# A change to a kernel

A Trainium2 kernel in Tile. Each change is traced through the code before it is run; then its result is given, and at the end why.

## The inputs

From the reference program:

~~~python
D_MODEL = 1024
BATCH = 1
SEQ = 1024
DEPTH = 2
N_META = 16
D_MIX = 1024
FOURIER_HEADS = 4
FOURIER_HEAD_DIM = 64
D_FOURIER = FOURIER_HEADS * FOURIER_HEAD_DIM
POOL_WINDOWS = (2, 4, 8, 16)
N_POOL_GROUPS = 4
POOL_GROUP_DIM = 64
D_POOL = N_POOL_GROUPS * POOL_GROUP_DIM
MLA_HEADS = 4
QK_NOPE_DIM = 128
QK_ROPE_DIM = 64
V_HEAD_DIM = 128
D_ATTN = MLA_HEADS * V_HEAD_DIM
Q_LORA_RANK = 384
KV_LORA_RANK = 256
ROPE_THETA = 10000.0
QUERY_BLOCK = 128
NORM_EPS = 1e-6
IN_SIZES = (D_FOURIER, D_FOURIER, D_POOL, D_POOL, Q_LORA_RANK, KV_LORA_RANK, QK_ROPE_DIM, D_ATTN)
D_IN = 2 * D_FOURIER + 2 * D_POOL + Q_LORA_RANK + KV_LORA_RANK + QK_ROPE_DIM + D_ATTN
kernel_name = "hymba_fnet_pool_mla_encoder"
_drawn_inputs = setup_inputs
def setup_inputs(seed: int = 0) -> dict:
    key = jax.random.key(seed)
    ks = jax.random.split(key, 13)
    f32 = jnp.float32
    nrm = lambda k, shape, fan: jax.random.normal(k, shape, f32) * (fan ** -0.5)
    return {
        "x": jax.random.normal(ks[0], (BATCH, SEQ, D_MODEL), f32),
        "meta_tokens": jax.random.normal(ks[1], (N_META, D_MODEL), f32),
        "norm_w": 1.0 + 0.02 * jax.random.normal(ks[2], (DEPTH, D_MODEL), f32),
        "w_in": nrm(ks[3], (DEPTH, D_MODEL, D_IN), D_MODEL),
        "fourier_w": nrm(ks[4], (DEPTH, FOURIER_HEADS, FOURIER_HEAD_DIM, FOURIER_HEAD_DIM), FOURIER_HEAD_DIM),
        "pool_w": nrm(ks[5], (DEPTH, N_POOL_GROUPS, POOL_GROUP_DIM, POOL_GROUP_DIM), POOL_GROUP_DIM),
        "pool_scale": 1.0 + 0.02 * jax.random.normal(ks[6], (DEPTH, D_POOL), f32),
        "q_norm_w": 1.0 + 0.02 * jax.random.normal(ks[7], (DEPTH, Q_LORA_RANK), f32),
        "w_uq": nrm(ks[8], (DEPTH, Q_LORA_RANK, MLA_HEADS * (QK_NOPE_DIM + QK_ROPE_DIM)), Q_LORA_RANK),
        "kv_norm_w": 1.0 + 0.02 * jax.random.normal(ks[9], (DEPTH, KV_LORA_RANK), f32),
        "w_ukv": nrm(ks[10], (DEPTH, KV_LORA_RANK, MLA_HEADS * (QK_NOPE_DIM + V_HEAD_DIM)), KV_LORA_RANK),
        "w_out": nrm(ks[11], (DEPTH, D_MIX, D_MODEL), D_MIX),
        "final_norm_w": 1.0 + 0.02 * jax.random.normal(ks[12], (D_MODEL,), f32),
    }
def setup_inputs(seed=0):
    import zlib
    import numpy as np
    out = dict(_drawn_inputs(seed))
    spreads = {}
    factors = {'norm_w': 4.224,
     'pool_scale': 7.785,
     'q_norm_w': 8.0,
     'kv_norm_w': 8.0,
     'final_norm_w': 2.888}
    for name, (base, spread) in spreads.items():
        noise = np.random.default_rng([zlib.crc32(name.encode()), seed]).standard_normal(out[name].shape)
        drawn = base * np.exp(spread * noise) if base else spread * noise
        out[name] = __import__('jax').numpy.asarray(drawn.astype(out[name].dtype))
    for name, factor in factors.items():
        out[name] = (out[name] * factor).astype(out[name].dtype)
    return out
~~~

## The kernel

This version passes the check below. Parts that the changes do not touch are left out, as marked.

~~~python
import math
from contextlib import ExitStack
import concourse.bass as bass
import concourse.tile as tile
from concourse import mybir
from concourse.masks import make_identity
from concourse._compat import with_exitstack
F32 = mybir.dt.float32
F32R = mybir.dt.float32r
AF = mybir.ActivationFunctionType
ALU = mybir.AluOpType
AX = mybir.AxisListType
P = 128
L = 1040
META = 16
DEPTH = 2
D = 1024
KC = D // P
HEADS = 4
EPS = 1e-6
SCALE = 192.0 ** -0.5
NF = 262
COL = dict(f=0, fg=256, p=512, pg=768, cq=1024, ckv=1408, kr=1664, ag=1728)
FULL = [(0, 348), (348, 348), (696, 344)]
REAL = [(0, 512), (512, 512)]
V_NORM, V_PS, V_Q, V_KV, V_FIN = 0, 16, 20, 26, 30
NVEC = 38
def fp(ap):
    return ap.bitcast(F32)
@with_exitstack
def hymba_encoder(ctx: ExitStack, tc: tile.TileContext, ht, win, wkr, vecs, fw, pw, wuq, wuk, wuv,
                  wout, cos_t, sin_t, dft_t, feat_t, fix_t, out):
    nc = tc.nc
    ctr = [0]
    def nm(s):
        ctr[0] += 1
        return f"{s}_{ctr[0]}"
    const = ctx.enter_context(tc.tile_pool(name="const", bufs=1))
    sl_pool = ctx.enter_context(tc.tile_pool(name="slabs", bufs=NSLAB))
    w_pool = ctx.enter_context(tc.tile_pool(name="weights", bufs=7))
    k2_pool = ctx.enter_context(tc.tile_pool(name="mid", bufs=NMID))
    sm_pool = ctx.enter_context(tc.tile_pool(name="small", bufs=4))
    psum = ctx.enter_context(tc.tile_pool(name="psum", bufs=6, space=bass.MemoryType.PSUM))
    dram = ctx.enter_context(tc.tile_pool(name="scratch", bufs=1, space=bass.MemoryType.DRAM))
    def slab(name, dt=F32, shape=(P, 1056)):
        return sl_pool.tile(list(shape), dt, tag="slab", name=nm(name))
    def mid(name, shape, dt=F32R):
        return k2_pool.tile(list(shape), dt, tag="mid", name=nm(name))
    def small(name, shape, bufs=4):
        return sm_pool.tile(list(shape), F32, tag=name, name=nm(name), bufs=bufs)
    def bank(tag="mm"):
        return psum.tile([P, 512], F32, tag=tag, name=nm(tag), bufs=NMM if tag == "mm" else 8 - NMM)
    def mm(o, a, b, first, last):
        nc.tensor.matmul(o, a, b, start=first, stop=last)
    def mm3(o, wh, wl, xh, xl, first, last):
        mm(o, wh, xh, first, False)
        mm(o, wh, xl, False, False)
        mm(o, wl, xh, False, last)
    def hilo(hi, lo, src):
        nc.scalar.copy(hi, src)
        nc.vector.tensor_tensor(lo, src, fp(hi), ALU.subtract)
    ident = const.tile([P, P], F32, name="ident")
    make_identity(nc, ident)
    ones = const.tile([P, P], F32R, name="ones")
    nc.gpsimd.memset(fp(ones), 1.0)
    vec = const.tile([P, NVEC], F32, name="vec")
    fix = const.tile([P, 2, 16], F32, name="fix")
    def col(base, i):
        return vec[:, base + i:base + i + 1]
    jobs = []
    for l in range(DEPTH):
        for name in ("ckv", "kr", "p", "pg", "f", "fg", "ag", "cq"):
            if name == "kr":
                for hf in range(2):
                    jobs.append(("kr", wkr[l, :, 4 * hf:4 * hf + 4, :], 4, 64))
                continue
            halves = [(t, hf) for t in range({"ag": 4, "cq": 3}.get(name, 2)) for hf in range(2)]
            if l == 0 and name == "ckv":
                halves = [(0, 0), (1, 0), (0, 1), (1, 1)]
            for t, hf in halves:
                jobs.append(("w", win[l, TILE_OF[name] + t, :, 4 * hf:4 * hf + 4, :], 4, 128))
        for h in range(HEADS):
            jobs.append(("w", wuk[l, h], 2, 128))
        for o in range(KC):
            jobs.append(("w", wout[l, o, :, 0:4, :], 4, 128))
        for t in (4, 5):
            jobs.append(("w", wuq[l, t], 3, 128))
        for k in range(2):
            jobs.append(("w", wuv[l, k].unsqueeze(1), 1, 512))
        for t in range(4):
            jobs.append(("w", wuq[l, t], 3, 128))
        for o in range(KC):
            jobs.append(("pair", wout[l, o, :, 4:8, :], 4, 128))
    raw, split = {}, {}
    pos = [0, 0, 0]
    def w_load(upto):
        while pos[0] < min(upto, len(jobs)):
            kind, src, k, m = jobs[pos[0]]
            t = w_pool.tile([P, k, m], F32, tag="raw", name=nm("wraw"), bufs=3)
            nc.sync.dma_start(t, src)
            raw[pos[0]] = t
            pos[0] += 1
    def w_split(upto):
        while pos[1] < min(upto, len(jobs)):
            i = pos[1]
            kind, src, k, m = jobs[i]
            r = raw.pop(i)
            if kind == "kr":
                t = w_pool.tile([P, k, 2 * m], F32R, tag="whl", name=nm("whl"))
                hilo(t[:, :, 0:m], t[:, :, m:2 * m], r)
                split[i] = (t, None)
            elif kind == "pair":
                t = slab("wp", F32R, (P, 2, k, m))
                hilo(t[:, 0], t[:, 1], r)
                split[i] = (t[:, 0], t[:, 1])
            else:
                hi = w_pool.tile([P, k, m], F32R, tag="whl", name=nm("whi"))
                lo = w_pool.tile([P, k, m], F32R, tag="whl", name=nm("wlo"))
                hilo(hi, lo, r)
                split[i] = (hi, lo)
            pos[1] += 1
    def w_get():
        i = pos[2]
        ahead = i + 1
        while ahead < min(i + 3, len(jobs)) and jobs[ahead][0] != "pair":
            ahead += 1
        w_load(ahead)
        w_split(ahead)
        w_load(ahead + 2)
        pos[2] += 1
        return split.pop(i)
    def inv_rms(ssq, n, count, eps_row=None, alloc=None, mul=1.0):
        alloc = alloc or slab
        v, y, t = alloc("v"), alloc("y"), alloc("nt")
        if n > 512:
            sh, sl = alloc("sh", F32R), alloc("sl", F32R)
            hilo(sh[:, :n], sl[:, :n], ssq[:, :n])
        for c0, m in (FULL if n == L else REAL if n == L - META else [(0, n)]):
            b = bank("t")
            if n > 512:
                mm(b[:, :m], ones, sh[:, c0:c0 + m], True, False)
                mm(b[:, :m], ones, sl[:, c0:c0 + m], False, True)
            else:
                mm(b[:, :m], fp(ones), ssq[:, c0:c0 + m], True, True)
            if eps_row is None:
                nc.vector.tensor_scalar(v[:, c0:c0 + m], b[:, :m], 1.0 / count, EPS, ALU.mult, ALU.add)
            else:
                nc.vector.scalar_tensor_tensor(v[:, c0:c0 + m], b[:, :m], 1.0 / count, eps_row[:, c0:c0 + m],
                                               ALU.mult, ALU.add)
        nc.scalar.activation(y[:, :n], v[:, :n], AF.Abs_reciprocal_sqrt)
        nc.scalar.activation(t[:, :n], y[:, :n], AF.Square)
        nc.vector.scalar_tensor_tensor(t[:, :n], t[:, :n], -0.5 * mul, v[:, :n], ALU.mult, ALU.mult)
        nc.vector.scalar_tensor_tensor(y[:, :n], t[:, :n], 1.5 * mul, y[:, :n], ALU.add, ALU.mult)
        return v, y
    def add_square(acc, x, n):
        q = slab("sq")
        nc.scalar.activation(q[:, :n], x[:, :n], AF.Square)
        if acc is None:
            return q
        nc.vector.tensor_tensor(acc[:, :n], acc[:, :n], q[:, :n], ALU.add)
        return acc
    def norm_in(l, k, hh, hl, h):
        w = col(V_NORM, 8 * l + k)
        nc.scalar.activation(hh, h, AF.Copy, scale=w)
        nc.vector.scalar_tensor_tensor(hl, h, w, fp(hh), ALU.mult, ALU.subtract)
    h1_d = dram.tile([KC, P, L], F32, name="h1_d")
    part_d = [dram.tile([KC, P, L], F32, name=f"part_d{l}") for l in range(DEPTH)]
    gate_d = [dram.tile([HEADS, P, L], F32, name=f"gate_d{l}") for l in range(DEPTH)]
    HH, hs, ssq = [], [], None
    nc.sync.dma_start(vec, vecs)
    w_load(1)
    for k in range(KC):
        h = slab("h")
        for c0, n in (FULL if k == 0 else [(0, L)]):
            nc.sync.dma_start(h[:, c0:c0 + n], ht[k, :, c0:c0 + n])
            if k == 0 and c0 == 0:
                w_load(2)
        hs.append(h)
        if k == 3:
            w_load(3)
    for k in range(KC):
        hh, hl = slab("hh", F32R), slab("hl", F32R)
        for c0, n in (FULL if k == 0 else [(0, L)]):
            norm_in(0, k, hh[:, c0:c0 + n], hl[:, c0:c0 + n], hs[k][:, c0:c0 + n])
        HH.append((hh, hl))
# ... lines 186 to 189 left out
    hs = []
    nc.sync.dma_start(fix, fix_t)
    for l in range(DEPTH):
        off = 0 if l == 0 else META
        NQ = L - off
        CQ = FULL if l == 0 else REAL
        h_src = ht if l == 0 else h1_d
        def in_tile(chunks, o0, evac):
            bs = [bank() for _ in chunks]
            for hf in range(2):
                hi, lo = w_get()
                for (c0, n), b in zip(chunks, bs):
                    for kk in range(4):
                        k = 4 * hf + kk
                        xh = HH[k][0][:, o0 + c0:o0 + c0 + n]
                        xl = HH[k][1][:, o0 + c0:o0 + c0 + n]
                        mm3(b[:, :n], hi[:, kk, :], lo[:, kk, :], xh, xl, k == 0, k == KC - 1)
                if hf == 0:
                    yield
            for (c0, n), b in zip(chunks, bs):
                evac(b[:, :n], c0, n)
        def run(gen):
            for _ in gen:
                pass
        def raw_tile(chunks, o0):
            z = slab("z")
            return z, in_tile(chunks, o0, lambda b, c0, n: nc.scalar.copy(z[:, c0:c0 + n], b))
        def scaled_tile(chunks, o0, shift=0, fn=None):
            z = slab("u")
            def evac(b, c0, n):
                o = z[:, shift + c0:shift + c0 + n]
                nc.vector.tensor_tensor(o, b, R[:, o0 + c0:o0 + c0 + n], ALU.mult)
                if fn is not None:
                    nc.scalar.activation(o, o, fn)
            return z, in_tile(chunks, o0, evac)
        def tile_now(pair):
            run(pair[1])
            return pair[0]
        zk = []
        if l == 0:
            zk = [slab("z"), slab("z")]
            bs = [[bank() for _ in FULL] for _ in range(2)]
            for hf in range(2):
                ws = [w_get(), w_get()]
                for kk in range(4):
                    k = 4 * hf + kk
                    for (hi, lo), bt in zip(ws, bs):
                        for (c0, n), b in zip(FULL, bt):
                            mm3(b[:, :n], hi[:, kk, :], lo[:, kk, :], HH[k][0][:, c0:c0 + n], HH[k][1][:, c0:c0 + n],
                                k == 0, k == KC - 1)
            for z, bt in zip(zk, bs):
                for (c0, n), b in zip(FULL, bt):
                    nc.scalar.copy(z[:, c0:c0 + n], b[:, :n])
            del ws, bs
            vh, R = inv_rms(ssq, L, D)
        else:
            zk.append(tile_now(raw_tile(FULL, 0)))
            vh, R = inv_rms(ssq, L, D)
            zk.append(tile_now(raw_tile(FULL, 0)))
        er = slab("er")
        nc.vector.tensor_scalar(er[:, :L], vh[:, :L], EPS, None, ALU.mult)
        s = add_square(add_square(None, zk[0], L), zk[1], L)
        del vh, ssq
        kz = slab("kz")
        ktmp = slab("ktmp")
        bs = [bank() for _ in FULL]
        for hf in range(2):
            t, _ = w_get()
            for ci, (c0, n) in enumerate(FULL):
                for kk in range(4):
                    k = 4 * hf + kk
                    b = bs[ci]
                    if k == 0:
                        mm(b[:, :n], t[:, kk, :], HH[k][0][:, c0:c0 + n], True, False)
                    mm(b[0:64, :n], t[:, kk, 0:64], HH[k][1][:, c0:c0 + n], False, False)
                    if k > 0:
                        mm(b[:, :n], t[:, kk, :], HH[k][0][:, c0:c0 + n], False, k == KC - 1)
        for (c0, n), b in zip(FULL, bs):
            nc.scalar.copy(ktmp[0:64, c0:c0 + n], b[64:128, :n])
            nc.vector.tensor_tensor(kz[0:64, c0:c0 + n], b[0:64, :n], ktmp[0:64, c0:c0 + n], ALU.add)
        nc.vector.tensor_tensor(kz[0:64, :L], kz[0:64, :L], R[0:64, :L], ALU.mult)
        ka, kb = slab("ka"), slab("kb")
        for i in range(4):
            nc.sync.dma_start(ka[32 * i:32 * i + 32, :L], kz[(i // 2) * 32:(i // 2) * 32 + 32, :L])
            nc.sync.dma_start(kb[32 * i:32 * i + 32, :L], kz[(1 - i // 2) * 32:(1 - i // 2) * 32 + 32, :L])
        cs, sn = slab("cos"), slab("sin")
        nc.sync.dma_start(cs[:, :L], cos_t)
        nc.sync.dma_start(sn[:, :L], sin_t)
        del kz, ktmp
        def normed(z, s, n, count, wbase, er_ap, mul=1.0):
            _, rr = inv_rms(s, n, count, er_ap, mul=mul)
            for i, zz in enumerate(z):
                nc.vector.scalar_tensor_tensor(zz[:, :n], zz[:, :n], col(wbase, i), rr[:, :n], ALU.mult, ALU.mult)
        def parts_of(z, n):
            res = []
            for zz in z:
                hi, lo = slab("ch", F32R), slab("cl", F32R)
                hilo(hi[:, :n], lo[:, :n], zz[:, :n])
                res.append((hi, lo))
            return res
        xp = []
        for j in range(2):
            x = tile_now(scaled_tile(FULL, 0, shift=8))
            nc.gpsimd.memset(x[:, 0:8], 0.0)
            nc.gpsimd.memset(x[:, 8 + L:16 + L], 0.0)
            xp.append(x)
            if j == 0:
                normed(zk, s, L, 256, V_KV + 2 * l, er[:, :L])
                del s
        nc.vector.tensor_tensor(ka[:, :L], ka[:, :L], cs[:, :L], ALU.mult)
        nc.vector.tensor_tensor(kb[:, :L], kb[:, :L], sn[:, :L], ALU.mult)
        nc.vector.tensor_tensor(ka[0:64, :L], ka[0:64, :L], kb[0:64, :L], ALU.subtract)
        nc.vector.tensor_tensor(ka[64:128, :L], ka[64:128, :L], kb[64:128, :L], ALU.add)
        del kb, cs, sn
        def windows(j):
            x = xp[j]
            lev = {}
            t = slab("t2")
            nc.vector.tensor_tensor(t[:, 0:1055], x[:, 0:1055], x[:, 1:1056], ALU.add)
            lev[2] = t
            w = 2
            top = 4 if j == 0 else 16
            n = 1055
            while w < top:
                rows = slice(64, 128) if 2 * w == top else slice(0, 128)
                t2 = slab("tw")
                n -= w
                nc.vector.tensor_tensor(t2[rows, 0:n], t[rows, 0:n], t[rows, w:w + n], ALU.add)
                w *= 2
                lev[w] = t2
                t = t2
            y = slab("yp")
            for half, w in enumerate((2, 4) if j == 0 else (8, 16)):
                r = slice(64 * half, 64 * half + 64)
                o = 8 - w // 2
                s_ = lev[w][r, o:o + L]
                for a, b in ((0, 0), (L - 8, 8)):
                    nc.vector.tensor_tensor(s_[:, a:a + 8], s_[:, a:a + 8], fix[r, j, b:b + 8], ALU.mult)
                nc.vector.scalar_tensor_tensor(y[r, :L], s_, 1.0 / w, x[r, 8:8 + L], ALU.mult, ALU.subtract)
            hi, lo = slab("yph", F32R), slab("ypl", F32R)
            hilo(hi[:, :L], lo[:, :L], y[:, :L])
            return hi, lo
        pwr = mid("pwr", [P, 2, P], F32)
        nc.sync.dma_start(pwr, pw[l].rearrange("j p c -> p j c"))
        pwh, pwl = mid("pwh", [P, 2, P]), mid("pwl", [P, 2, P])
        hilo(pwh, pwl, pwr)
        MIX = [None] * 4
        def split_mix(i, m):
            hi, lo = slab("mh", F32R), slab("ml", F32R)
            hilo(hi[:, :NQ], lo[:, :NQ], m[:, :NQ])
            MIX[i] = (hi, lo)
        def pool_mix(j):
            m = slab("pm")
            hi, lo = yp[j]
            for c0, n in CQ:
                b = bank()
                mm3(b[:, :n], pwh[:, j, :], pwl[:, j, :], hi[:, off + c0:off + c0 + n], lo[:, off + c0:off + c0 + n],
                    True, True)
                nc.vector.scalar_tensor_tensor(m[:, c0:c0 + n], b[:, :n], col(V_PS, 2 * l + j), PG[j][:, c0:c0 + n],
                                               ALU.mult, ALU.mult)
            split_mix(2 + j, m)
            yp[j] = PG[j] = None
        FH = []
        def fold(j):
            x = Fs[j]
            fe, fo = slab("fe"), slab("fo")
            nc.vector.tensor_tensor(fe[:, 1:521], x[:, 1:521], x[:, 1039:519:-1], ALU.add)
            nc.vector.tensor_tensor(fe[:, 0:1], x[:, 0:1], x[:, 0:1], ALU.add)
            nc.vector.tensor_tensor(fo[:, 1:521], x[:, 1:521], x[:, 1039:519:-1], ALU.subtract)
            nc.vector.memset(fo[:, 0:1], 0.0)
            a = slab("fa", shape=(P, 4, 264))
            for i, (src, op) in enumerate(((fe, ALU.add), (fe, ALU.subtract), (fo, ALU.subtract), (fo, ALU.add))):
                nc.vector.tensor_tensor(a[:, i, 0:261], src[:, 0:261], src[:, 520:259:-1], op)
            hi, lo = slab("fah", F32R, (P, 4, 264)), slab("fal", F32R, (P, 4, 264))
            hilo(hi[:, :, 0:261], lo[:, :, 0:261], a[:, :, 0:261])
            FH.append((hi, lo))
        yp, PG = [], []
        PG.append(tile_now(scaled_tile(CQ, off, fn=AF.Silu)))
        yp.append(windows(0))
        PG.append(tile_now(scaled_tile(CQ, off, fn=AF.Silu)))
        Fs = [tile_now(scaled_tile(FULL, 0))]
        yp.append(windows(1))
        del xp, x
        pool_mix(0)
        Fs.append(tile_now(scaled_tile(FULL, 0)))
        FG = [tile_now(scaled_tile(CQ, off, fn=AF.Silu))]
        pool_mix(1)
        del PG, yp
        fold(0)
        fold(1)
        del Fs
        fwr = mid("fwr", [P, 2, P], F32)
        nc.sync.dma_start(fwr, fw[l].rearrange("j p c -> p j c"))
        feat = mid("feat", [P, 2, P], F32)
        nc.sync.dma_start(feat, feat_t)
        mc = slab("mc", F32R, (P, 2, 4, P))
        b = bank("t")
        for part in range(2):
            for j in range(2):
                nc.tensor.matmul(b[:, (2 * part + j) * P:(2 * part + j + 1) * P], feat[:, part, :], fwr[:, j, :],
                                 start=True, stop=True)
        hilo(mc[:, 0], mc[:, 1], b.rearrange("p (a c) -> p a c", a=4))
        del fwr, feat
        FG.append(tile_now(scaled_tile(CQ, off, fn=AF.Silu)))
        Y = [slab("y0"), slab("y1")]
        def dft_z(ty):
            tabs, zs = [], []
            for c in range(3):
                t = mid("dt", [87, 2, NF])
                nc.gpsimd.dma_start(t, dft_t[ty, c])
                tabs.append(t)
            for c in range(3):
                b = bank("t")
                for j in range(2):
                    r = slice(87 * c, 87 * c + 87)
                    ah, al = FH[j][0][:, ty, r], FH[j][1][:, ty, r]
                    mi = 2 * (ty // 2) + j
                    mm3(b[0:87, j * P:(j + 1) * P], ah, al, mc[:, 0, mi, :], mc[:, 1, mi, :], True, True)
                z = mid("zt", [87, 2, 256])
                hilo(z[:, 0, :], z[:, 1, :], b[0:87, 0:256])
                zs.append(z)
            return tabs, zs
        def dft_y(ty, tz, cc):
            tabs, zs = tz
            odd = ty % 2
            for j in range(2):
                b = bank()
                for c in range(3):
                    zh, zl = zs[c][:, 0, j * P:(j + 1) * P], zs[c][:, 1, j * P:(j + 1) * P]
                    mm3(b[:, :NF], zh, zl, tabs[c][:, 0, :], tabs[c][:, 1, :], c == 0, c == 2)
                if ty < 2:
                    t = mid("sb", [P, NF], F32)
                    nc.scalar.copy(t, b[:, :NF])
                    cc.append(t)
                    continue
                y = Y[j]
                if odd:
                    nc.vector.tensor_tensor(y[:, 1:520:2], cc[j][:, 0:260], b[:, 0:260], ALU.subtract)
                    nc.vector.tensor_tensor(y[:, 1039:520:-2], cc[j][:, 0:260], b[:, 0:260], ALU.add)
                else:
                    nc.vector.tensor_tensor(y[:, 0:521:2], cc[j][:, 0:261], b[:, 0:261], ALU.subtract)
                    nc.vector.tensor_tensor(y[:, 1038:521:-2], cc[j][:, 1:260], b[:, 1:260], ALU.add)
        tz, cc = None, []
        seq = (0, 2, 1, 3)
        for t in range(HEADS):
            g, gen = scaled_tile(CQ, off, fn=AF.Silu)
            tz = dft_z(seq[t])
            next(gen)
            dft_y(seq[t], tz, cc)
            if seq[t] > 1:
                cc = []
            tz = None
            run(gen)
            nc.sync.dma_start(gate_d[l][t, :, :NQ], g[:, :NQ])
            del g, gen
        del FH, mc, R
        for j in range(2):
            nc.vector.tensor_tensor(FG[j][:, :NQ], FG[j][:, :NQ], Y[j][:, off:off + NQ], ALU.mult)
            split_mix(j, FG[j])
        del FG, Y
        zq, s = [], None
        for t in range(3):
            z = tile_now(raw_tile(CQ, off))
            s = add_square(s, z, NQ)
            zq.append(z)
            if t == 0:
                CK = parts_of(zk, L)
                del zk
            if t == 1:
                KRH, KRL = slab("krh", F32R), slab("krl", F32R)
                hilo(KRH[:, :L], KRL[:, :L], ka[:, :L])
                del ka
        del HH, z
        def nope(src, kc, chunks, name):
            hi, lo = slab(name + "h", F32R), slab(name + "l", F32R)
            wh, wl = w_get()
            for c0, n in chunks:
                b = bank()
                for k in range(kc):
                    mm3(b[:, :n], wh[:, k, :], wl[:, k, :], src[k][0][:, c0:c0 + n], src[k][1][:, c0:c0 + n],
                        k == 0, k == kc - 1)
                hilo(hi[:, c0:c0 + n], lo[:, c0:c0 + n], b[:, :n])
            return hi, lo
        KN = [nope(CK, 2, FULL, "kn") for _ in range(HEADS)]
        for o in range(KC):
            h = slab("hres")
            nc.sync.dma_start(h[:, :NQ], h_src[o, :, off:off + NQ])
            wh, wl = w_get()
            for c0, n in CQ:
                b = bank()
                for k in range(4):
                    mm3(b[:, :n], wh[:, k, :], wl[:, k, :], MIX[k][0][:, c0:c0 + n], MIX[k][1][:, c0:c0 + n],
                        k == 0, k == 3)
                nc.vector.tensor_tensor(h[:, c0:c0 + n], h[:, c0:c0 + n], b[:, :n], ALU.add)
            nc.sync.dma_start(part_d[l][o, :, :NQ], h[:, :NQ])
            del h
            if o == 0:
                normed(zq, s, NQ, 384, V_Q + 3 * l, er[:, off:off + NQ], SCALE)
                del s, er
            if o == 3:
                CQN = parts_of(zq, NQ)
                del zq
        del MIX
        cs, sn = slab("cos"), slab("sin")
        nc.sync.dma_start(cs[:, :NQ], cos_t[:, off:off + NQ])
        nc.sync.dma_start(sn[:, :NQ], sin_t[:, off:off + NQ])
        q1, q2 = slab("q1"), slab("q2")
        ta, tb = slab("ta"), slab("tb")
        w1, w2 = w_get(), w_get()
        for c0, n in CQ:
            r = slice(c0, c0 + n)
            b1, b2 = bank(), bank()
            for b, (wh, wl) in ((b1, w1), (b2, w2)):
                for k in range(3):
                    mm3(b[:, :n], wh[:, k, :], wl[:, k, :], CQN[k][0][:, r], CQN[k][1][:, r], k == 0, k == 2)
            nc.vector.tensor_tensor(q1[:, r], b1[:, :n], cs[:, r], ALU.mult)
            nc.vector.tensor_tensor(tb[:, r], b1[:, :n], sn[:, r], ALU.mult)
            nc.vector.tensor_tensor(ta[:, r], b2[:, :n], sn[:, r], ALU.mult)
            nc.vector.tensor_tensor(q2[:, r], b2[:, :n], cs[:, r], ALU.mult)
        nc.vector.tensor_tensor(q1[:, :NQ], q1[:, :NQ], ta[:, :NQ], ALU.subtract)
        nc.vector.tensor_tensor(q2[:, :NQ], q2[:, :NQ], tb[:, :NQ], ALU.add)
        del ta, tb, cs, sn
        parts = []
        for q in (q1, q2):
            hi, lo = slab("qrh", F32R), slab("qrl", F32R)
            hilo(hi[:, :NQ], lo[:, :NQ], q[:, :NQ])
            parts += [hi, lo]
        del q1, q2, q, hi, lo
        QR = []
        for h in range(HEADS):
            t = slab("qr", F32R)
            for i, src in enumerate(parts):
                nc.sync.dma_start(fp(t[32 * i:32 * i + 32, :NQ]), fp(src[32 * h:32 * h + 32, :NQ]))
            QR.append(t)
        del parts, src, t
        crh = const.tile([P, 2, 80], F32R, name=nm("crh"), tag="crh")
        crl = const.tile([P, 2, 80], F32R, name=nm("crl"), tag="crl")
        for i, t in enumerate((crh, crl)):
            nc.gpsimd.memset(fp(t), 0.0)
            for k in range(2):
                for r in (0, 32, 64):
                    nc.vector.tensor_copy(t[:, k, r:r + 16], fp(CK[k][i][:, 1024:1040]))
        wv = [w_get() for _ in range(2)]
        VV = []
        vr = const.tile([80, 512], F32R, name=nm("vr"), tag="vr")
        for c in range(9):
            b = bank()
            m = 80 if c == 8 else P
            for k in range(2):
                if c == 8:
                    xh, xl = crh[:, k, :], crl[:, k, :]
                else:
                    xh, xl = CK[k][0][:, c * P:(c + 1) * P], CK[k][1][:, c * P:(c + 1) * P]
                mm3(b[0:m, :], xh, xl, wv[k][0][:, 0, :], wv[k][1][:, 0, :], k == 0, k == 1)
            if c == 8:
                nc.scalar.copy(vr, b[0:80, :])
                nc.vector.tensor_tensor(vr[64:80, :], b[64:80, :], fp(vr[64:80, :]), ALU.subtract)
            else:
                v = slab("v", F32R, (P, 2, 512))
                hilo(v[:, 0, :], v[:, 1, :], b)
                VV.append(v)
        del CK, wv
        QN = [nope(CQN, 3, CQ, "qn") for _ in range(2)]
        groups = [(h, g, [256 * g, 256 * g + P]) for h in range(HEADS) for g in range(4)]
        def scores(h, c):
            qs = slice(c, c + P)
            (qh, ql), (kh, kl) = QN[h], KN[h]
            mx = small("mx", [P, 4])
            bs = []
            for i, (c0, n) in enumerate(FULL):
                ks = slice(c0, c0 + n)
                o = bank()[:, :n]
                mm(o, qh[:, qs], kh[:, ks], True, False)
                mm(o, qh[:, qs], kl[:, ks], False, False)
                mm(o, ql[:, qs], kh[:, ks], False, False)
                mm(o, QR[h][:, qs], KRH[:, ks], False, False)
                mm(o, QR[h][:, qs], KRL[:, ks], False, True)
                nc.vector.tensor_reduce(mx[:, i:i + 1], o, AX.X, ALU.max)
                bs.append(o)
            nc.vector.tensor_reduce(mx[:, 3:4], mx[:, 0:3], AX.X, ALU.max, negate=True)
            return P, mx, bs
        def scores_rest():
            q3h, q3l = mid("q3h", [P, 5, 64]), mid("q3l", [P, 4, 64])
            nc.gpsimd.memset(fp(q3h), 0.0)
            nc.gpsimd.memset(fp(q3l), 0.0)
            for h in range(HEADS):
                r = slice(16 * h, 16 * h + 16)
                nc.gpsimd.tensor_copy(q3h[:, h, r], fp(QN[h][0][:, 1024:1040]))
                nc.gpsimd.tensor_copy(q3l[:, h, r], fp(QN[h][1][:, 1024:1040]))
                nc.gpsimd.tensor_copy(q3h[:, 4, r], fp(QR[h][:, 1024:1040]))
            mx = small("mx", [P, 4])
            bs = []
            for i, (c0, n) in enumerate(FULL):
                ks = slice(c0, c0 + n)
                o = bank()[0:64, :n]
                for h in range(HEADS):
                    mm3(o, q3h[:, h, :], q3l[:, h, :], KN[h][0][:, ks], KN[h][1][:, ks], h == 0, False)
                mm(o, q3h[:, 4, :], KRH[:, ks], False, False)
                mm(o, q3h[:, 4, :], KRL[:, ks], False, True)
                nc.vector.tensor_reduce(mx[0:64, i:i + 1], o, AX.X, ALU.max)
                bs.append(o)
            nc.vector.tensor_reduce(mx[0:64, 3:4], mx[0:64, 0:3], AX.X, ALU.max, negate=True)
            return 64, mx, bs
        def transposes_rest(p):
            t3 = sm_pool.tile([P, 2, 8, 64], F32R, tag="t3", name=nm("t3"), bufs=1)
            r3 = sm_pool.tile([16, 2, 64], F32R, tag="r3", name=nm("r3"), bufs=1)
            b = bank("t")
            bv = b.rearrange("p (a c) -> p a c", a=8)
            for kc in range(8):
                nc.tensor.transpose(bv[:, kc, :], p[0:64, kc * P:(kc + 1) * P], ident[0:64, 0:64])
            hilo(t3[:, 0], t3[:, 1], bv)
            b = bank("t")
            nc.tensor.transpose(b[0:16, 0:64], p[0:64, 1024:1040], ident[0:64, 0:64])
            hilo(r3[:, 0, :], r3[:, 1, :], b[0:16, 0:64])
            return t3, r3
        def soft(sc, eng=None):
            m, mx, bs = sc
            p = slab("p")
            sums = small("sums", [P, 4])
            for i, (c0, n) in enumerate(FULL):
                nc.scalar.activation(p[0:m, c0:c0 + n], bs[i], AF.Exp, bias=mx[0:m, 3:4],
                                     accum_out=sums[0:m, i:i + 1])
            nc.vector.tensor_reduce(sums[0:m, 3:4], sums[0:m, 0:3], AX.X, ALU.add)
            nc.vector.reciprocal(sums[0:m, 3:4], sums[0:m, 3:4])
            if eng is nc.scalar:
# ... lines 615 to 620 left out
        def transposes(grp, which):
# ... lines 622 to 624 left out
            for kp in which:
                b = bank("t")
                if kp == 4:
                    for t in range(2):
                        nc.tensor.transpose(b[0:16, t * P:(t + 1) * P], ps[t][:, 1024:1040], ident)
                    pr = sm_pool.tile([80, 272], F32R, tag="pr", name=nm("pr"), bufs=2)
# ... lines 631 to 669 left out
        CO = [(0, 256), (256, 256), (512, 264), (776, 264)] if l == 0 else [(256 * i, 256) for i in range(4)]
        last = l + 1 == DEPTH
        HN, ssn = [], None
        def out_mm(ci, o):
            c0, n = CO[ci]
            b = bank()
            for k in range(4):
                mm3(b[:, :n], WP[o][0][:, k, :], WP[o][1][:, k, :], mixa[k][0][:, c0:c0 + n],
                    mixa[k][1][:, c0:c0 + n], k == 0, k == 3)
            return b
        def out_load(ci, q):
            c0, n = CO[ci]
            t = slab("hq", shape=(P, 4, 264))
            nc.sync.dma_start(t[:, :, :n], part_d[l][4 * q:4 * q + 4, :, c0:c0 + n].rearrange("o p n -> p o n"))
            return t
# ... lines 685 to 702 left out
        def final_rms(ci):
            c0, n = CO[ci]
            return inv_rms(ssn[:, c0:c0 + n], n, D, alloc=lambda s_, dt=F32: mid(s_, [P, 272], dt))[1]
        def final_out(ci, ts, r):
            c0, n = CO[ci]
            for o in range(KC):
                h = ts[o // 4][:, o % 4, :n]
                eng = nc.gpsimd if o == 3 or o == 5 else nc.vector
                eng.tensor_tensor(h, h, r[:, :n], ALU.mult)
                if o % 2 == 1:
                    nc.sync.dma_start(out[o - 1:o + 1, :, c0:c0 + n].rearrange("o p n -> p o n"),
                                      ts[o // 4][:, o % 4 - 1:o % 4 + 1, :n])
        prev, pend, rest = None, None, None
        for gi, (h, g, tiles) in enumerate(groups):
# ... lines 717 to 787 left out
NSLAB = 36
NMID = 10
NMM = 6
TILE_OF = dict(f=0, fg=2, p=4, pg=6, cq=8, ckv=11, ag=13)
def _tables():
    import numpy as np
    def parts(x):
        hi = x.astype(np.float32)
        def r12(v):
            m, e = np.frexp(v)
            return np.ldexp(np.rint(m * 4096.0) / 4096.0, e)
        hi = r12(x)
        lo = r12(x - hi)
        return hi.astype(np.float32), lo.astype(np.float32)
    inv = np.float32(1.0) / (10000.0 ** (np.arange(0, 64, 2) / 64)).astype(np.float32)
    ang = (np.arange(L, dtype=np.float32)[:, None] * inv[None, :]).astype(np.float64)
    cos_t = np.tile(np.cos(ang).astype(np.float32).T, (4, 1))
    sin_t = np.tile(np.sin(ang).astype(np.float32).T, (4, 1))
# ... lines 806 to 830 left out
    return dict(cos_t=cos_t, sin_t=sin_t, dft_t=dft, feat_t=feat, fix_t=fix)
# ... lines 832 to 839 left out
    for name, c0 in starts.items():
# ... lines 841 to 843 left out
    def cols(v):
        return v.reshape(-1, P).T
# ... lines 846 to 862 left out
    wout = w_out.reshape(DEPTH, KC, P, KC, P).transpose(0, 3, 2, 1, 4)
    return dict(ht=ht, win=win, wkr=wkr, vecs=vecs, fw=fw, pw=pw, wuq=wuq, wuk=wuk, wuv=wuv, wout=wout, **_tables())
_INS = ["ht", "win", "wkr", "vecs", "fw", "pw", "wuq", "wuk", "wuv", "wout", "cos_t", "sin_t", "dft_t", "feat_t",
        "fix_t"]
def kernel(**inputs):
# ... lines 868 to 873 left out
    for name in _INS:
        a = np.ascontiguousarray(lay[name])
        arrays[f"in_{name}"] = a
        args.append(nc.dram_tensor(f"in_{name}", a.shape, mybir.dt.from_np(a.dtype), kind="ExternalInput").ap())
    args.append(nc.dram_tensor("out_0", (KC, P, L - META), F32, kind="ExternalOutput").ap())
# ... lines 879 to 884 left out
~~~

## The check

Each version is built for the chip and then run in the instruction-level simulator with its race detector on. The run must end, and the outputs must be finite and agree with the reference within bounds. A version can fail by a data race, a semaphore race, a deadlock, NaN or inf, wrong values, a read of memory that it has not written, or a refusal by the build. The simulator fills memory that was never written with NaN and refuses most reads of bytes that still belong to an earlier tile. Tile gives a tile its slot at its first write; tiles of one tag take their slots in the order in which the code first writes them, while other ready work may be reordered; a deadlock over slots is found when the kernel is built.

## Change 1, to the kernel above

~~~diff
--- before.py
+++ after.py
@@ -81,8 +81,6 @@
                 jobs.append(("w", win[l, TILE_OF[name] + t, :, 4 * hf:4 * hf + 4, :], 4, 128))
         for h in range(HEADS):
             jobs.append(("w", wuk[l, h], 2, 128))
-        for o in range(KC):
-            jobs.append(("w", wout[l, o, :, 0:4, :], 4, 128))
         for t in (4, 5):
             jobs.append(("w", wuq[l, t], 3, 128))
         for k in range(2):
@@ -334,10 +332,6 @@
         pwh, pwl = mid("pwh", [P, 2, P]), mid("pwl", [P, 2, P])
         hilo(pwh, pwl, pwr)
         MIX = [None] * 4
-        def split_mix(i, m):
-            hi, lo = slab("mh", F32R), slab("ml", F32R)
-            hilo(hi[:, :NQ], lo[:, :NQ], m[:, :NQ])
-            MIX[i] = (hi, lo)
         def pool_mix(j):
             m = slab("pm")
             hi, lo = yp[j]
@@ -347,7 +341,7 @@
                     True, True)
                 nc.vector.scalar_tensor_tensor(m[:, c0:c0 + n], b[:, :n], col(V_PS, 2 * l + j), PG[j][:, c0:c0 + n],
                                                ALU.mult, ALU.mult)
-            split_mix(2 + j, m)
+            MIX[2 + j] = m
             yp[j] = PG[j] = None
         FH = []
         def fold(j):
@@ -445,7 +439,7 @@
         del FH, mc, R
         for j in range(2):
             nc.vector.tensor_tensor(FG[j][:, :NQ], FG[j][:, :NQ], Y[j][:, off:off + NQ], ALU.mult)
-            split_mix(j, FG[j])
+            MIX[j] = FG[j]
         del FG, Y
         zq, s = [], None
         for t in range(3):
@@ -460,6 +454,8 @@
                 hilo(KRH[:, :L], KRL[:, :L], ka[:, :L])
                 del ka
         del HH, z
+        normed(zq, s, NQ, 384, V_Q + 3 * l, er[:, off:off + NQ], SCALE)
+        del s, er
         def nope(src, kc, chunks, name):
             hi, lo = slab(name + "h", F32R), slab(name + "l", F32R)
             wh, wl = w_get()
@@ -471,25 +467,100 @@
                 hilo(hi[:, c0:c0 + n], lo[:, c0:c0 + n], b[:, :n])
             return hi, lo
         KN = [nope(CK, 2, FULL, "kn") for _ in range(HEADS)]
-        for o in range(KC):
-            h = slab("hres")
-            nc.sync.dma_start(h[:, :NQ], h_src[o, :, off:off + NQ])
-            wh, wl = w_get()
-            for c0, n in CQ:
-                b = bank()
-                for k in range(4):
-                    mm3(b[:, :n], wh[:, k, :], wl[:, k, :], MIX[k][0][:, c0:c0 + n], MIX[k][1][:, c0:c0 + n],
-                        k == 0, k == 3)
-                nc.vector.tensor_tensor(h[:, c0:c0 + n], h[:, c0:c0 + n], b[:, :n], ALU.add)
-            nc.sync.dma_start(part_d[l][o, :, :NQ], h[:, :NQ])
-            del h
-            if o == 0:
-                normed(zq, s, NQ, 384, V_Q + 3 * l, er[:, off:off + NQ], SCALE)
-                del s, er
-            if o == 3:
-                CQN = parts_of(zq, NQ)
-                del zq
-        del MIX
+        H = NQ // 2
+        HC = [(0, 260), (260, 260)] if l == 0 else [(0, 512)]
+        XO = {n_: [None, None] for n_ in ("B11", "B21", "B22", "T1", "T2", "T3", "T4")}
+        def x_split(name, k, src):
+            t = slab("xo", F32R)
+            hilo(t[:, 0:H], t[:, H:2 * H], src)
+            XO[name][k] = t
+        for k in range(2):
+            x_split("B21", k, MIX[2 + k][:, 0:H])
+            x_split("B22", k, MIX[2 + k][:, H:NQ])
+        for k in range(2):
+            b11, b12 = MIX[k][:, 0:H], MIX[k][:, H:NQ]
+            b21, b22 = MIX[2 + k][:, 0:H], MIX[2 + k][:, H:NQ]
+            x_split("B11", k, b11)
+            nc.gpsimd.tensor_tensor(b11, b12, b11, ALU.subtract)
+            nc.gpsimd.tensor_tensor(b12, b22, b12, ALU.subtract)
+            nc.gpsimd.tensor_tensor(b22, b22, b11, ALU.subtract)
+            nc.gpsimd.tensor_tensor(b21, b21, b22, ALU.subtract)
+            x_split("T1", k, b11)
+            x_split("T2", k, b22)
+            x_split("T3", k, b12)
+            x_split("T4", k, b21)
+        del MIX, b11, b12, b21, b22
+        def out_weights(i):
+            ra, rb = [w_pool.tile([P, 4, P], F32, tag="raw", name=nm("wraw"), bufs=3) for _ in range(2)]
+            nc.sync.dma_start(ra, wout[l, 2 * i, :, 0:4, :])
+            nc.sync.dma_start(rb, wout[l, 2 * i + 1, :, 0:4, :])
+            s12, s34 = mid("ws", [P, 4, P], F32), mid("ws", [P, 4, P], F32)
+            nc.gpsimd.tensor_tensor(s12[:, 0:2], rb[:, 0:2], rb[:, 2:4], ALU.add)
+            nc.gpsimd.tensor_tensor(s12[:, 2:4], s12[:, 0:2], ra[:, 0:2], ALU.subtract)
+            nc.gpsimd.tensor_tensor(s34[:, 0:2], ra[:, 0:2], rb[:, 0:2], ALU.subtract)
+            nc.gpsimd.tensor_tensor(s34[:, 2:4], ra[:, 2:4], s12[:, 2:4], ALU.subtract)
+            wa = [w_pool.tile([P, 4, P], F32R, tag="whl", name=nm("whl")) for _ in range(2)]
+            wb = [w_pool.tile([P, 2, P], F32R, tag="whl", name=nm("whl")) for _ in range(2)]
+            w12 = [mid("wsh", [P, 4, P]) for _ in range(2)]
+            w34 = [mid("wsh", [P, 4, P]) for _ in range(2)]
+            hilo(wa[0], wa[1], ra)
+            hilo(w12[0], w12[1], s12)
+            hilo(w34[0], w34[1], s34)
+            hilo(wb[0], wb[1], rb[:, 2:4])
+            return dict(A11=(wa, 0), A12=(wa, 2), A22=(wb, 0), S1=(w12, 0), S2=(w12, 2), S3=(w34, 0), S4=(w34, 2))
+        def product(w, wn, xn, bs, first):
+            (hi, lo), o0 = w[wn]
+            for (c0, n), b in zip(HC, bs):
+                for k in range(2):
+                    xh, xl = XO[xn][k][:, c0:c0 + n], XO[xn][k][:, H + c0:H + c0 + n]
+                    mm3(b[:, :n], hi[:, o0 + k, :], lo[:, o0 + k, :], xh, xl, first and k == 0, k == 1)
+                    del xh, xl
+            if w is wl_last:
+                XO[xn] = None
+        def banks():
+            return [bank() for _ in HC]
+        def each(bs, fn):
+            for (c0, n), b in zip(HC, bs):
+                fn(c0, n, b[:, :n])
+        def add_bank(dst, src, o0):
+            return lambda c0, n, b: nc.vector.tensor_tensor(dst[:, o0 + c0:o0 + c0 + n], src[:, c0:c0 + n], b, ALU.add)
+        def out_first(i, w):
+            ha, hb = slab("hres"), slab("hres")
+            for j, h in enumerate((ha, hb)):
+                nc.sync.dma_start(h[:, :NQ], h_src[2 * i + j, :, off:off + NQ])
+            u = slab("u2")
+            ba = banks()
+            product(w, "A11", "B11", ba, True)
+            each(ba, lambda c0, n, b: nc.scalar.copy(u[:, c0:c0 + n], b))
+            bb = banks()
+            product(w, "S2", "T2", bb, True)
+            each(bb, add_bank(u, u, 0))
+            nc.gpsimd.tensor_tensor(ha[:, H:NQ], ha[:, H:NQ], u[:, 0:H], ALU.add)
+            product(w, "A12", "B21", ba, False)
+            each(ba, add_bank(ha, ha, 0))
+            bc = banks()
+            product(w, "S3", "T3", bc, True)
+            each(bc, add_bank(u, u, H))
+            nc.gpsimd.tensor_tensor(hb[:, 0:H], hb[:, 0:H], u[:, H:NQ], ALU.add)
+            nc.gpsimd.tensor_tensor(hb[:, H:NQ], hb[:, H:NQ], u[:, H:NQ], ALU.add)
+            bd = banks()
+            product(w, "S1", "T1", bd, True)
+            each(bd, add_bank(hb, hb[:, H:NQ], H))
+            product(w, "A22", "T4", bc, True)
+            each(bc, add_bank(hb, hb, 0))
+            product(w, "S4", "B22", bd, False)
+            each(bd, add_bank(ha, ha[:, H:NQ], H))
+            for j, h in enumerate((ha, hb)):
+                nc.sync.dma_start(part_d[l][2 * i + j, :, :NQ], h[:, :NQ])
+        wo, wl_last = out_weights(0), None
+        for i in range(KC // 2):
+            cur = wo
+            wl_last = cur if i == 3 else None
+            wo = out_weights(i + 1) if i < 3 else None
+            out_first(i, cur)
+        del XO, wo, cur, wl_last
+        CQN = parts_of(zq, NQ)
+        del zq
         cs, sn = slab("cos"), slab("sin")
         nc.sync.dma_start(cs[:, :NQ], cos_t[:, off:off + NQ])
         nc.sync.dma_start(sn[:, :NQ], sin_t[:, off:off + NQ])
~~~

### Trace

1. The diff, in order.
 - Job list: the eight `wout[l, o, :, 0:4, :]` jobs of each layer leave the `w_get` stream.
 - `split_mix` is removed; `MIX[i]` is now one F32 slab instead of a hi/lo pair.
 - `normed(zq, ...)` moves ahead of `KN`.
 - The output loop becomes a 2x2 block scheme with seven products: `x_split` fills 14 slabs; `out_weights` uses tags `raw` (bufs=3), `whl` (bufs=7) and `mid` (10); `product` uses tag `mm` (6 banks); `out_first` uses three slabs per trip.
 - `CQN` is built after that loop.

2. Algebra of the blocks. The weights give S1 = A21+A22, S2 = S1-A11, S3 = A11-A21 and S4 = A12-S2. The data gives b11 = B12-B11 (T1), b12 = B22-B12 (T3), b22 = B22-T1 (T2) and b21 = B21-T2, which is T4 with its sign turned. With P1 = A11·B11, U2 = P1 + S2·T2 and U3 = U2 + S3·T3, the code forms:
 - `ha[0:H]` += P1 + A12·B21.
 - `ha[H:]` += U2 + S1·T1 + S4·B22.
 - `hb[0:H]` += U3 + A22·(B21-T2).
 - `hb[H:]` += U3 + S1·T1.
 These are the four correct blocks. B21 and B22 are split before their in-place overwrites, and B11 before its own. The values are right.

3. Accumulation in PSUM. Does `product(w, "A12", "B21", ba, False)` lose P1 that sits in `ba`? Its first matmul has start false and the same columns. The Trainium skill's PSUM page says a matmul without `first_mm` adds where the bit is set, and that the last flag clears nothing. Each `bank()` tile is a whole bank, so another group's start cannot clear it. The read of `ba` between the groups is ordered by dependencies. P1 survives, and the same reasoning covers `bd`.

4. PSUM slots, layer 0. `HC` has two chunks, so `ba`, `bb`, `bc` and `bd` take two banks each, eight in all over 6. `bd` is first written after `bb` was read into `u` and `ba` into `ha`; both have their last access earlier in code order. Four slots can come back in time.

5. Slabs. Before `x_split`: zq 3, CK 4, KRH/KRL 2, KN 8, MIX 4, making 21. XO adds 7 x 2 = 14, making 35 of 36. `del MIX, b11, ...` brings it to 31, and `ha`, `hb`, `u` make 34. Widths: 2H = 1040 in layer 0 and 1024 in layer 1, inside 1056. Whether an old name from the left-out lines 186 to 189 holds one more slab is not visible; one more would give at most 36. This fits.

6. Tag `mid`. One `out_weights` call needs `ws` 2 and `wsh` 4. With the previous trip's four `wsh` still live that is 4 + 2 + 4 = 10 of 10. It fits, and the `ws` tiles have only readers inside the same call.

7. Operand legality. The gpsimd instructions work on SBUF slabs and weight tiles only, none on PSUM. `hilo(wb[0], wb[1], rb[:, 2:4])` has [P, 2, P] on both sides. `A22=(wb, 0)` indexes rows 0 and 1 of it, and `A12=(wa, 2)` rows 2 and 3 of a four-row tile. Every name has a writer before its reader.

8. Tag `raw` across the boundary of the job stream. What does the stream hold when `out_weights(0)` runs? The last `w_get` before it is for `wuk[l, 3]`; call its index i. The following jobs are now i+1 = `wuq[l,4]`, i+2 = `wuq[l,5]`, i+3 = `wuv[l,0]`, i+4 = `wuv[l,1]`. In `w_get`, `ahead` starts at i+1 and runs while `ahead < min(i + 3, ...)`, since none of those is a pair, so it ends at i+3.
 - `w_split(ahead)` has split everything through i+2.
 - `w_load(ahead + 2)` has loaded through i+4.
 So `raw` (bufs=3) holds the two tiles of i+3 and i+4, already written by DMA and not yet split.

9. The first trip of `out_weights`. `ra` takes the third `raw` slot. `rb` needs a fourth. Which release could give it one?
 - `ra` is read by `nc.gpsimd.tensor_tensor(s34[:, 0:2], ra[:, 0:2], rb[:, 0:2], ALU.subtract)`, which needs `rb` itself, so `ra` cannot be released first.
 - The tile of i+3 is released by its `hilo` in `w_split`, called from the next `w_get`, in `w1, w2 = w_get(), w_get()`, after the whole output loop.
 - The tile of i+4 is split later still.

10. Could the scheduler move the split of i+3 forward? That `hilo` writes two new `whl` tiles, and tiles of one tag are first written in code order. Before them stand `wa[0]`, `wa[1]`, `wb[0]`, `wb[1]` of `out_weights(0)`. `wb[0]` and `wb[1]` are written from `rb[:, 2:4]`. So the split of i+3 waits for `wb`, `wb` waits for `rb`, and `rb` waits for the split of i+3: a closed cycle, the same on every schedule.

11. Tag `whl` independently. After the last `KN` call, `split` still holds hi and lo for i+1 and i+2, which is 4 tiles. `out_weights(0)` asks for 4 more, so 8 of 7. The fourth, `wb[1]`, would need a slot released: that of a tile of i+1, whose readers are the rope-query matmuls, which need `CQN`, or that of `wa[0]` or `wa[1]`, whose readers are the `A11` and `A12` products. `CQN` is written into slabs by `parts_of` after all the output loop's slabs, including the later trips' `u`, which need later weights. Those later `whl` tiles come after `wb[1]`. So a tile of i+1 is not released in time, but `wa[0]` and `wa[1]` are, since their products need no `wb` tile: this is a wait and not a second cycle.

12. Does the removed block explain the earlier balance? Formerly the `wout` tiles were themselves jobs, so each was split and popped in stream order and the look-ahead never sat in front of a tile needed sooner. Now the look-ahead keeps two `raw` and four `whl` slots across a loop that takes its weights outside the stream. No printed line drains `raw` or `split` before `out_weights(0)`.

13. Weighing. The algebra, PSUM accumulation, slabs, banks and `mid` count all close. The `raw` cycle of steps 8 to 10 is certain in layer 0, and comes before any instruction can run. The forecast is that slot allocation finds the deadlock when the kernel is built, at `rb` first.

Verdict before the run: it deadlocks (chance of passing: 3 in 100).

### Result

The version deadlocked.

~~~text
DeadlockException: Deadlock detected!
Tile pr_671_3989 (needed by I-3990, InstMemset from kernel.py::702) is waiting for a slot of tag 'pr' of pool 'small' (bufs=2); all of that tag's slots are held by pr_605_3641, pr_635_3779.
Tile crh_1592_8978 (needed by I-8980, InstMemset from kernel.py::599) is waiting for a slot of tag 'crh' of pool 'const' (bufs=1); all of that tag's slots are held by crh_517_3202.
Tile crl_1593_8979 (needed by I-8987, InstMemset from kernel.py::599) is waiting for a slot of tag 'crl' of pool 'const' (bufs=1); all of that tag's slots are held by crl_518_3203.
Tile wraw_394_2501 (needed by I-2503, InstDMACopy from kernel.py::496) is waiting for a slot of tag 'raw' of pool 'weights' (bufs=3); all of that tag's slots are held by wraw_367_2386, wraw_375_2421, wraw_393_2500.
If the tiles on a line above must be live at the same time, raise bufs= for their tag or give some of them another tag.
  line 950, in kernel: with tile.TileContext(nc, schedule_with_timeline_sim=True) as tc:
~~~

## Trying a fix

Steps 8 to 10 found it: `wraw_394` is `rb` of layer 0's first `out_weights`, `wraw_393` is `ra`, and `wraw_367` and `wraw_375` are the look-ahead jobs of step 8. Capping the look-ahead at the last `wuk` job also frees the four `whl` slots of step 11.

~~~diff
--- before.py
+++ after.py
@@ -68,5 +68,5 @@
     def col(base, i):
         return vec[:, base + i:base + i + 1]
-    jobs = []
+    jobs, stops = [], []
     for l in range(DEPTH):
         for name in ("ckv", "kr", "p", "pg", "f", "fg", "ag", "cq"):
@@ -82,4 +82,5 @@
         for h in range(HEADS):
             jobs.append(("w", wuk[l, h], 2, 128))
+        stops.append(len(jobs))
         for t in (4, 5):
             jobs.append(("w", wuq[l, t], 3, 128))
@@ -90,8 +91,9 @@
         for o in range(KC):
             jobs.append(("pair", wout[l, o, :, 4:8, :], 4, 128))
+    stops.append(len(jobs))
     raw, split = {}, {}
     pos = [0, 0, 0]
     def w_load(upto):
-        while pos[0] < min(upto, len(jobs)):
+        while pos[0] < min(upto, stops[0]):
             kind, src, k, m = jobs[pos[0]]
             t = w_pool.tile([P, k, m], F32, tag="raw", name=nm("wraw"), bufs=3)
@@ -100,5 +102,5 @@
             pos[0] += 1
     def w_split(upto):
-        while pos[1] < min(upto, len(jobs)):
+        while pos[1] < min(upto, stops[0]):
             i = pos[1]
             kind, src, k, m = jobs[i]
@@ -560,4 +562,5 @@
             out_first(i, cur)
         del XO, wo, cur, wl_last
+        stops.pop(0)
         CQN = parts_of(zq, NQ)
         del zq
~~~

No job past `wuk[l, 3]` is loaded or split until the output loop ends, so `ra` and `rb` find `raw` slots and the four `whl` tiles fit. A next trip's eighth `whl` tile waits only for `out_first(i)`, which needs nothing of it. Afterwards the stream refills three jobs, six `whl` tiles, as before. No space is added. The remaining risks are `mid` at 10 of 10, slabs at 35 of 36, and rounding of the block scheme, never yet run. Chance of passing: 82 in 100.

The patched version stopped with an error in the simulator.

~~~text
RuntimeError: I-2574: start=False matmul into mm_412_2541 outside an open accumulation group in that PSUM bank (none started, already stopped, or the data belongs to another group): missing start=True?
~~~

### A second try, on top of the first

The deadlock is gone; the simulator now shows a fault that it hid. The message says that I-2574 writes `mm_412_2541` with start False although no group is open there. `product` ends every call with stop at `k == 1`, so `"A11"` closes the group in `ba`. Then `product(w, "A12", "B21", ba, False)` goes on in that bank as if it were open; step 3 allowed this because the stop flag clears no bits. `product(w, "S4", "B22", bd, False)` repeats the slip after `"S1"`. Withholding stop would keep the group open over the copy into `u`, and no printed line shows that the simulator takes such a read. So each product opens its own group, and the first value in `ba` and `bd` is added into `ha` before the second overwrites it.

~~~diff
--- before.py
+++ after.py
@@ -535,9 +535,10 @@
             product(w, "A11", "B11", ba, True)
             each(ba, lambda c0, n, b: nc.scalar.copy(u[:, c0:c0 + n], b))
+            each(ba, add_bank(ha, ha, 0))
             bb = banks()
             product(w, "S2", "T2", bb, True)
             each(bb, add_bank(u, u, 0))
             nc.gpsimd.tensor_tensor(ha[:, H:NQ], ha[:, H:NQ], u[:, 0:H], ALU.add)
-            product(w, "A12", "B21", ba, False)
+            product(w, "A12", "B21", ba, True)
             each(ba, add_bank(ha, ha, 0))
             bc = banks()
@@ -549,7 +550,8 @@
             product(w, "S1", "T1", bd, True)
             each(bd, add_bank(hb, hb[:, H:NQ], H))
+            each(bd, add_bank(ha, ha[:, H:NQ], H))
             product(w, "A22", "T4", bc, True)
             each(bc, add_bank(hb, hb, 0))
-            product(w, "S4", "B22", bd, False)
+            product(w, "S4", "B22", bd, True)
             each(bd, add_bank(ha, ha[:, H:NQ], H))
             for j, h in enumerate((ha, hb)):
~~~

Both continued groups now start afresh, so no start-False matmul follows a stop. `ha[0:H]` still gains `A11` and `A12` products, and `ha[H:]` gains `S1` and `S4` products, with the seven products kept. Reads of `ba` and `bd` precede the overwrites in code order, so Tile orders them. No tile is added. What remains is rounding of the block scheme against the bounds, and anything in the second layer not yet reached. Chance of passing: 86 in 100.

The patched version passed the check.

The run confirms that the capped look-ahead and the self-contained groups together pass, though it was not run on a chip. The first try cures the deadlock. The second only meets a simulator rule: by step 3 the bits on a chip would have kept both sums without it. Together they give up loading `wuq` and `wuv` and splitting `wuq` ahead during the output loop, and accumulating two sums in PSUM. Another place to mend, not tried here, is the job list, with the tiles of `ra` and `rb` as jobs in the order of the loop.

## Why change 1 failed

The rule stated with the check decides the deadlock: tiles of one tag are first written in code order. Before the change each `wout` tile was a job, so the stream consumed `raw` tiles in the order in which it loaded them.

The second fault is the simulator's own rule, shown by its message: for matmuls issued as here, one with start False needs an open group in its bank, and stop closes the group. The Trainium skill's PSUM page says that the last flag has no observable effect on hardware, so step 3's reading of the chip stands.

On a chip. The build stops while the instructions are being ordered, so no program exists and nothing reaches a chip.

The trace in hindsight. The forecast of the deadlock was right, and for the reported cause; steps 8 to 10 decided it. The words "at `rb` first" in step 13 are neither borne out nor refuted, since the message gives no order in time among its four waits. The first message settles the `raw` cycle only. The `whl` shortage of step 11 follows from the code, 4 + 4 = 8 of 7, but is a wait and not a cycle; the patched version does not have it at `out_weights(0)`, because no `wuq` tile is split before the output loop ends. Step 3 asked whether the bits keep P1, and not whether the simulator takes a start False matmul after a stop; here it does not, and step 13's claim that the PSUM accumulation closes fails for the check. Step 5 left open whether lines left out hold another slab; the pass shows that the slab slots suffice, not how many are held.

To carry over. When loads are taken out of a prefetch stream but keep its pool tags, count the slots the look-ahead already holds at that point, and check whether their release waits, through data or through the order of first writes in any tag, for the new tiles. When a PSUM sum is continued by a later call, check also whether its group is still open, since the simulator can refuse the matmul otherwise.
